# A change to a kernel

A Trainium2 kernel in raw Bass. Each change is traced through the code before it is run; then its result is given, and at the end why.

## The inputs

From the reference program:

~~~python
D_MODEL = 1024
BATCH = 1
SEQ = 256
DEPTH = 4
DEC_BATCH = 1
DEC_SEQ = 64
PAST_LEN = 128
CHUNK = 64
N_MIXERS = 3
N_A = (DEPTH + 2) // 3
N_B = (DEPTH + 1) // 3
N_C = DEPTH // 3
NORM_EPS = 1e-6
ROPE_THETA = 500000.0
Q_BLOCK = 128
A_HEADS = 16
A_HEAD_DIM = 64
A_KV_HEADS = 2
A_ROT = A_HEAD_DIM // 4
IDX_HEADS = 8
IDX_DIM = 64
IDX_ROT = IDX_DIM // 4
TOPK_MAX = 256
A_O_Q = A_HEADS * A_HEAD_DIM
A_O_K = A_O_Q + A_KV_HEADS * A_HEAD_DIM
A_O_V = A_O_K + A_KV_HEADS * A_HEAD_DIM
A_O_QI = A_O_V + IDX_HEADS * IDX_DIM
A_O_KI = A_O_QI + IDX_DIM
A_IN = A_O_KI + IDX_HEADS
B_HEAD_DIM = 64
B_HEADS = D_MODEL // B_HEAD_DIM
B_DECAY_LORA = 64
B_ICL_LORA = 64
B_GATE_LORA = 128
B_GN_EPS = 64e-5
C_HEADS = 16
C_NOPE = 64
C_ROPE = 32
C_V = 64
C_Q_RANK = 512
C_KV_RANK = 256
C_IN = C_Q_RANK + C_KV_RANK + C_ROPE
D_FF = 2816
CONV_W = 3
kernel_name = 'hybrid_dsa_rwkv7_mla_convffn_step'
F32 = jnp.float32
~~~

The reference program's inputs, by name, type and shape:

~~~text
x_prompt: float32 [1, 256, 1024]
x_sample: float32 [1, 64, 1024]
cache_a_k: float32 [2, 1, 128, 2, 64]
cache_a_v: float32 [2, 1, 128, 2, 64]
cache_a_idx: float32 [2, 1, 128, 64]
state_b_wkv: float32 [1, 1, 16, 64, 64]
state_b_shift: float32 [1, 1, 1024]
cache_c_latent: float32 [1, 1, 128, 256]
cache_c_rope: float32 [1, 1, 128, 32]
state_ffn_conv: float32 [4, 1, 2, 5632]
n_mix: float32 [4, 1024]
n_ffn: float32 [4, 1024]
n_final: float32 [1024]
a_w_in: float32 [2, 1024, 1864]
a_w_out: float32 [2, 1024, 1024]
b_mu: float32 [1, 6, 1024]
b_w_rkv: float32 [1, 3, 1024, 1024]
b_w0: float32 [1, 1024]
b_w1: float32 [1, 1024, 64]
b_w2: float32 [1, 64, 1024]
b_a0: float32 [1, 1024]
b_a1: float32 [1, 1024, 64]
b_a2: float32 [1, 64, 1024]
b_g1: float32 [1, 1024, 128]
b_g2: float32 [1, 128, 1024]
b_k_k: float32 [1, 1024]
b_k_a: float32 [1, 1024]
b_r_k: float32 [1, 16, 64]
b_ln_w: float32 [1, 1024]
b_ln_b: float32 [1, 1024]
b_w_out: float32 [1, 1024, 1024]
c_w_in: float32 [1, 1024, 800]
c_g_q: float32 [1, 512]
c_g_kv: float32 [1, 256]
c_w_uq: float32 [1, 512, 1536]
c_w_ukv: float32 [1, 256, 2048]
c_w_out: float32 [1, 1024, 1024]
f_w_up: float32 [4, 1024, 5632]
f_w_conv: float32 [4, 3, 5632]
f_b_conv: float32 [4, 5632]
f_w_down: float32 [4, 2816, 1024]
~~~

## The kernel

This version passes the check below. Parts that the changes do not touch are left out, as marked.

~~~python
from contextlib import ExitStack
import numpy as np
import concourse.bass as bass
from concourse import mybir
F32 = mybir.dt.float32
F32R = mybir.dt.float32r
ALU = mybir.AluOpType
ACT = mybir.ActivationFunctionType
D, KD = 1024, 8
SEQ, DEC, PAST = 256, 64, 128
T = DEC + SEQ
KEYS = PAST + T
DEPTH, DFF = 4, 2816
NF = DFF // 128
TG = T + 2
# ... lines 16 to 19 left out
REPLACED, INVALID, OFF = -3.3e38, -2.0e38, -1e30
# ... lines 21 to 25 left out
VOFF, _n = {}, 0
for _name, _rows in VECS:
    VOFF[_name] = _n
    _n += _rows
NVEC = _n
VGROUPS = -(-NVEC // 128)
# ... lines 32 to 40 left out
def constants():
# ... lines 42 to 56 left out
    def tables(rot):
        half = rot // 2
# ... lines 59 to 61 left out
    def rotate(rot, base, n, m):
        p = np.zeros((n, m), np.float32)
        half = rot // 2
# ... lines 65 to 114 left out
        self.layer = None
# ... lines 116 to 120 left out
def build(nc, i_, o_):
# ... lines 122 to 131 left out
    for layer in range(DEPTH):
# ... lines 133 to 169 left out
        for m, half in DOWN_ORDER:
# ... lines 171 to 180 left out
    with ExitStack() as ctx:
        base = [-(-nc.sbuf_base // 64) * 64]
        def at(name, shape, dt, offset):
            return nc.alloc_sbuf_tensor_at(name, shape, dt, offset=offset)
        def size(shape):
            b = 4
            for x in shape[1:]:
                b *= x
            return -(-b // 64) * 64
        def sb(name, shape, dt=F32):
            t = at(name, shape, dt, base[0])
            base[0] += size(shape)
            return t
        def sem(name):
            return ctx.enter_context(nc.semaphore(name))
        xT = sb("xT", [128, KD, T])
        con = sb("con", [128, NCONST])
        V = sb("V", [128, VGROUPS * 128])
        raw_at = base[0]
        raw = [sb(f"raw{j}", [128, SLOT]) for j in range(2)]
        hi = [sb(f"hi{j}", [128, SLOT], F32R) for j in range(2)]
        lo = [sb(f"lo{j}", [128, SLOT], F32R) for j in range(2)]
# ... lines 203 to 208 stand in the diff
        rms_at = base[0]
        rms = sb("rms", [128, T])
        rstd = sb("rstd", [128, T])
        xn = sb("xn", [128, 2, T])
# ... lines 213 to 215 left out
        def region(start):
            pos = [start]
            def take(name, shape, dt=F32):
                t = at(name, shape, dt, pos[0])
                pos[0] += size(shape)
# ... lines 221 to 230 left out
        xin = take("xin", [128, 3, D])
# ... lines 232 to 238 left out
        ust = take("ust", [128, 2, 2, 2 * NF])
# ... lines 240 to 247 left out
        PT = take("PT", [128, 1024])
# ... lines 249 to 267 left out
        SC = take("SC", [128, 576])
        SW = take("SW", [128, 576])
# ... lines 270 to 292 left out
        LATH, LATL = (take(nm, [128, 2, KEYS], F32R) for nm in ("LATH", "LATL"))
        take = region(over)
        HN = take("HN", [128, KD, T])
        XX = take("XX", [128, KD, T])
        AR = take("AR", [128, 2, KD, T])
        LW, R = AR[:, 0, :, :], AR[:, 1, :, :]
        MX = LW
        K = take("K", [128, KD, T])
        A = take("A", [128, KD, T])
        VV = take("VV", [128, KD, T])
        over_s = over + 7 * size([128, KD, T])
        take = region(over_s + size([128, KD, T]))
        G = take("G", [128, KD, T])
# ... lines 306 to 324 left out
        JJ = [at(f"JJ{par}", [128, 2, PAIRS, 2 * CHUNK], F32, spots[par][0]) for par in range(2)]
        KBt = [at(f"KBt{par}", [128, 2, PAIRS, CHUNK], F32, spots[par][1]) for par in range(2)]
        UV = [at(f"UV{par}", [128, 2, PAIRS, CHUNK], F32, spots[par][1] + 2 * PART_B) for par in range(2)]
        KB = at("KB", [128, PAIRS, 2 * CHUNK], F32, x_at + PART_B)
        SSi = chunk_parts("SSi", sq_at)
        RH, X1, DT, Z0, Z1 = (chunk_parts(nm, over + PART_B * z) for z, nm in enumerate(("RH", "X1", "DT", "Z0", "Z1")))
        HT = chunk_parts("HT", x_at)
# ... lines 332 to 339 left out
        psum = [ctx.enter_context(nc.psum_tensor(f"bank{b}", [128, 512], F32)) for b in range(8)]
        w_raw = [sem("w_raw0"), sem("w_raw1")]
        (w_hi, w_lo, mm_done, con_in, vec_in, x_in, cache_in, stored) = map(
            sem, "w_hi w_lo mm_done con_in vec_in x_in cache_in stored".split())
        (vt_ready, v_copied, xt_ready, x_done, sq_done, ssq_done, ms_done, rms_done, xn_done) = map(
            sem, "vt_ready v_copied xt_ready x_done sq_done ssq_done ms_done rms_done xn_done".split())
        (u_evac, c2_done, hist_done, ust_done, ffn_step, silu_done, g_done, ust_turned, ust_copied) = map(
            sem, "u_evac c2_done hist_done ust_done ffn_step silu_done g_done ust_turned ust_copied".split())
        (tile_evac, perm_done, cos_done, rope_done, turned, turned_in, rows_out, dots_done, relu_done, score_done,
         mask_done, mask_copied) = map(sem, ("tile_evac perm_done cos_done rope_done turned turned_in rows_out dots_done "
                                             "relu_done score_done mask_done mask_copied").split())
        (qk_done, max_done, exp_done, prob_done, pt_turned, pt_act, pt_dve, pv_done, oh_done, ol_done) = map(
            sem, "qk_done max_done exp_done prob_done pt_turned pt_act pt_dve pv_done oh_done ol_done".split())
        rows_turned = sem("rows_turned")
        (swap_done, dve_c, act_c, pool_c, pads_set, y_turned, y_copied, xh_done, rstd_done, u_raw, cosr_done, rows_scaled) = map(
            sem, "swap_done dve_c act_c pool_c pads_set y_turned y_copied xh_done rstd_done u_raw cosr_done rows_scaled".split())
        NORMS = [("in", 8)]
        for layer in range(DEPTH):
# ... lines 358 to 360 left out
        norm_base = np.cumsum([0] + [n for _, n in NORMS]).tolist()
        norm_of, k_ = {}, 1
        for layer in range(DEPTH):
# ... lines 364 to 369 left out
        norm_final = k_ - 1
        x_norms = [j for j, (_, n) in enumerate(NORMS) if n == 8]
        xs_of = {j: s for s, j in enumerate(x_norms)}
        class Chain:
            def __init__(self, eng, s):
                self.eng, self.s, self.n = eng, s, 0
            def __call__(self, ins):
                ins.then_inc(self.s, 1)
                self.n += 1
                self.eng.wait_ge(self.s, self.n)
        def gain(j, k):
            name, layer = j
            return vcol(name, layer * 8 + k if name != "n_final" else k)
        GAIN = {}
        for layer in range(DEPTH):
            GAIN[norm_of[layer, "mix"]] = ("n_mix", layer)
            GAIN[norm_of[layer, "ffn"]] = ("n_ffn", layer)
        GAIN[norm_final] = ("n_final", 0)
        TILES = ((0, 64), (64, 128), (192, 128))
        (mix_done, rkv_evac, lora_in, lora_mid, lora_act, lora_out, lora_evac, shift_set, shift_turned, shift_out) = map(
            sem, "mix_done rkv_evac lora_in lora_mid lora_act lora_out lora_evac shift_set shift_turned shift_out".split())
        (mx_done, lora_mix, mix_raw, mix_hi, cc_done, decay_done, kk_sq, hs_done, hs_root, hs_inv, fanned, kk_used, gain_done, keys_done, bonus_in, bonus_out) = map(
            sem, "mx_done lora_mix mix_raw mix_hi cc_done decay_done kk_sq hs_done hs_root hs_inv fanned kk_used gain_done keys_done bonus_in bonus_out".split())
# ... lines 393 to 398 stand in the diff
        PREP = ("J0", "J1", "J2", "J3", "T0", "T1", "vt0", "vt1")
        PE_ORDER = [(nm, 0) for nm in ("s0", "mT", "m") + PREP]
        for c in range(CHUNKS + 1):
# ... lines 402 to 445 left out
        def _(sp):
            sp.dma_start(con[:, :], i_["const"]).then_inc(con_in, 16)
            xs, xp = i_["x_sample"][0], i_["x_prompt"][0]
            sp.dma_start(xin[0:64, 0, :], xs).then_inc(x_in, 16)
            sp.dma_start(xin[:, 1, :], xp[0:128]).then_inc(x_in, 16)
            sp.dma_start(xin[:, 2, :], xp[128:256]).then_inc(x_in, 16)
# ... lines 452 to 456 left out
            def wait_free(n):
                if not isinstance(n, int) or n >= 2:
                    sp.wait_ge(w_hi, n - 1)
                    sp.wait_ge(w_lo, n - 1)
            n = 0
            while n < N:
                s = slabs[n]
                if s.kind == "up":
                    layer = s.layer
                    w = i_["f_w_up"][layer]
                    with sp.Fori(0, NF // 2) as i:
                        for j in range(2):
                            wait_free(i * 2 + (n + j))
                            dst = raw[(n + j) % 2][:, 0:2048].rearrange("p (k w) -> p k w", w=256)
                            for h in range(2):
                                src = w[:, bass.ds((i * 2 + j) * 128 + h * DFF, 128)].rearrange("(k p) n -> p k n", p=128)
                                sp.dma_start(dst[:, :, h * 128:h * 128 + 128], src).then_inc(w_raw[(n + j) % 2], 16)
                    n += NF
                else:
                    wait_free(n)
                    if s.kind == "out" and s.layer == 1 and s.idx == 0:
                        sp.wait_ge(rec_pe, PE_AT["q", CHUNKS - 1])
                        taken(sp, "p8", CHUNKS - 1)
                    if s.kind == "out" and s.layer == 1 and s.idx == 1:
# ... lines 481 to 486 stand in the diff
        for layer in range(DEPTH):
            R0[layer], E0[layer], Q0[layer], ROWS_BEFORE[layer] = r_, e_, q_, w_
            mixer = layer % 3
# ... lines 490 to 494 left out
        XN = {j: 8 * z for z, j in enumerate(j for j in x_norms if j != norm_of[1, "mix"])}
        def norm_next(layer):
            return norm_of[layer + 1, "mix"] if layer + 1 < DEPTH else norm_final
        LATE = {j for j in XN if j != norm_final}
        @block.gpsimd
        def _(pool):
            chain = Chain(pool, pool_c)
            stores = [0]
            def store(dst, src):
                pool.dma_start(dst, src).then_inc(stored, 16)
                stores[0] += 1
# ... lines 506 to 517 left out
            def squares(j, n_tiles=8):
                for k in range(n_tiles):
                    c = norm_base[j] + k + 1
                    pool.wait_ge(sq_done, c)
                    if k == 0:
                        if j:
                            pool.wait_ge(ms_done, j)
                        pool.tensor_copy(ssq[:, :], sq[:, (c - 1) % 2, :]).then_inc(ssq_done, 1)
                    else:
                        pool.wait_ge(ssq_done, c - 1)
                        pool.tensor_tensor(ssq[:, :], ssq[:, :], sq[:, (c - 1) % 2, :], ALU.add).then_inc(ssq_done, 1)
            squares(0)
            def split_lo(n, first, end):
# ... lines 531 to 533 left out
                for part in range(first, end):
                    c_ = slice(w_ * part, w_ * part + w_)
                    ins = pool.tensor_tensor(lo[n % 2][:, c_], raw[n % 2][:, c_], hi[n % 2][:, c_].bitcast(F32), ALU.subtract)
                if end == 4:
                    ins.then_inc(w_lo, 1)
            def rope(q, t_count, cos, sin, dst, rows=128):
# ... lines 540 to 542 left out
                c_, s_ = qcos[0:rows, q % 2, :], qsin[0:rows, q % 2, :]
                pool.tensor_tensor(c_, qraw[0:rows, q % 2, :], cos, ALU.mult).then_inc(cos_done, 1)
# ... lines 545 to 547 left out
                pool.tensor_tensor(dst, c_, s_, ALU.add).then_inc(rope_done, 1)
            def ffn(layer):
# ... lines 550 to 553 left out
                for j in range(2):
                    ins = pool.memset(upad[:, j, :, 66:68], 0.0)
                ins.then_inc(pads_set, 1)
                pool.wait_ge(rstd_done, norm_of[layer, "ffn"] + 1)
                def step(f, j, first):
                    if not first:
                        pool.wait_ge(ffn_step, (f + (F0 - 2)) * 6 + 4)
                    pool.tensor_copy(upad[:, j, :, 0:2], st[:, :, :, bass.ds(f, 1)].rearrange("p r h f -> p h (r f)")
                                     ).then_inc(hist_done, 1)
                    pool.wait_ge(u_raw, f + (F0 + 1))
                    for c, n_ in ((0, 64), (64, SEQ)):
                        cols_ = slice(c + 2 + 2 * (c > 0), c + 2 + 2 * (c > 0) + n_)
                        ins = pool.tensor_tensor(upad[:, j, :, cols_], upad[:, j, :, cols_],
                                                 rstd[:, c:c + n_].rearrange("p (o n) -> p o n", o=1).to_broadcast([128, 2, n_]), ALU.mult)
                    ins.then_inc(u_evac, 1)
                    pool.wait_ge(u_evac, f + (F0 + 1))
                    for seg, c in ((0, 64), (1, TG)):
                        ins = pool.tensor_copy(
                            ust[:, seg, :, :].rearrange("p r (h f) -> p h r f", h=2)[:, :, :, bass.ds(f, 1)].rearrange("p h r f -> p h (r f)"),
                            upad[:, j, :, c:c + 2])
                    ins.then_inc(ust_done, 1)
                for j in range(2):
                    step(j, j, True)
# ... lines 577 to 583 stand in the diff
                for dst, src in ((L1[:, :, 0:64], i_["b_w1"][0].rearrange("(k p) n -> p k n", p=128)),
                                 (L1[:, :, 64:128], i_["b_a1"][0].rearrange("(k p) n -> p k n", p=128)),
                                 (L1[:, :, 128:256], i_["b_g1"][0].rearrange("(k p) n -> p k n", p=128)),
                                 (L2[0:64, 0, :], i_["b_w2"][0]), (L2[64:128, 0, :], i_["b_a2"][0]), (L2[:, 1, :], i_["b_g2"][0])):
                    pool.dma_start(dst, src).then_inc(lora_in, 16)
                pool.wait_ge(shift_out, 1)
                for z, name in enumerate(("b_shift_sample", "b_shift_prompt")):
                    store(o_[name][0, 0].rearrange("(k q) -> k q", q=128), shot[8 * z:8 * z + 8, :])
                state = i_["state_b_wkv"][0, 0].rearrange("(q e) i j -> e i q j", e=2)
                for m in range(KD):
# ... lines 594 to 596 left out
                    chain(pool.tensor_tensor(K[:, m, :], K[:, m, :], sq[:, m % 2, :], ALU.mult))
# ... lines 598 to 658 left out
            for layer in range(DEPTH):
                mixer, inst = layer % 3, layer // 3
                if mixer == 0:
                    if inst:
                        pool.wait_ge(x_done, 8 * xs_of[norm_of[layer, "mix"]] + 8)
# ... lines 664 to 670 left out
                    pool.tensor_tensor(sinr[:, :], C("sin_a"), rstd[:, :], ALU.mult).then_inc(cosr_done, 1)
# ... lines 672 to 676 left out
                    for z, (c, n_) in enumerate(TILES):
# ... lines 678 to 684 left out
                        store(dst[2], KIo[0:n_, z, :])
# ... lines 686 to 694 left out
                    squares(norm_of[layer, "ffn"])
                elif mixer == 1:
                    pool_rwkv(layer)
                    squares(norm_of[layer, "ffn"])
                else:
                    pool_mla(layer)
                    squares(norm_of[layer, "ffn"])
                ffn(layer)
                pool.wait_ge(ust_copied, layer + 1)
# ... lines 704 to 712 stand in the diff
        def _(pe):
            ident, ones = C("ident"), C("ones")
            def ready(n):
# ... lines 716 to 719 left out
            def product(out, n, c0, xh, xl, m=128, start=True, stop=True, before=None):
                wh, wl = parts(n)
                kt = slabs[n].kt
                for k in range(kt):
# ... lines 724 to 728 left out
                    last = pe.matmul(out, b, xh(k), start=False, stop=(stop and k == kt - 1))
                last.then_inc(mm_done, 1)
            def x_ready(j):
                return lambda k: pe.wait_ge(xn_done, XN[j] + k + 1)
            def turn(out, in_):
                n_ = in_.shape[0]
                return pe.transpose(out, in_, ident[0:n_, 0:n_])
            def mean_square(j):
                pe.wait_ge(ssq_done, norm_base[j + 1])
                pe.matmul(psum[7][:, 0:T], ones, ssq[:, :], start=True, stop=True).then_inc(ms_done, 1)
            pe.wait_ge(con_in, 16)
            pe.wait_ge(vec_in, 16 * vec_loads[0])
            for g in range(VGROUPS):
# ... lines 742 to 744 left out
                turn(psum[2 + g % 2][:, 0:n_], vrows[0:n_, g, :]).then_inc(vt_ready, 1)
            pe.wait_ge(x_in, 48)
            for k in range(KD):
                if k >= 2:
                    pe.wait_ge(x_done, k - 1)
                for z, (c, n_) in enumerate(TILES):
                    last = turn(psum[k % 2][:, c:c + n_], xin[0:n_, z, k * 128:(k + 1) * 128])
                last.then_inc(xt_ready, 1)
            def qk(q, qt, kt_of, kdim):
# ... lines 754 to 759 left out
                for e in range(2):
                    last = pe.matmul(psum[5][64 * e:64 * e + 64, 0:192], qt(e)[:, 0:64], kt_of(e)[:, 0:192], start=True, stop=True)
                last.then_inc(qk_done, 1)
            def turn_probs(q):
# ... lines 764 to 774 left out
                turn(psum[7][0:64, 384:512], L[:, 896:960]).then_inc(pt_turned, 1)
            def values(q, vals):
# ... lines 777 to 790 left out
                for e in range(2):
                    vs = vals(e)[1]
                    last = pe.matmul(outs[e][:, 0:64], vs, PT[0:64, 896 + 64 * e:960 + 64 * e], start=False, stop=True,
                                     skip_group_check=True)
                last.then_inc(pv_done, 1)
            def mixer_out(layer, xh, xl, wait):
# ... lines 797 to 799 left out
                for m in range(KD):
# ... lines 801 to 803 left out
                    if m >= 2:
                        pe.wait_ge(x_done, xb + m - 1)
                    product(psum[4 + m % 2][:, 0:T], n, 128 * (m % 2), xh, xl)
            def ffn(layer):
                F0 = NF * layer
                u0, d0 = first_slab[layer, "up"], first_slab[layer, "down"]
                jn = norm_of[layer, "ffn"]
                def up(f, n, j, first, before=None):
                    pe.wait_ge(w_lo, f + (u0 + 1))
                    if not first:
                        pe.wait_ge(u_raw, f + (F0 - 1))
                    for h in range(2):
                        product(psum[2 * j + h][:, 0:T], n, 128 * h, lambda k: XH[:, k, :], lambda k: XL[:, k, :],
                                before=before if h == 0 else None)
                        if before and h == 0:
                            mean_square(jn)
                for j in range(2):
                    up(j, u0 + j, j, True, x_ready(jn) if j == 0 else None)
                with pe.Fori(1, NF // 2) as i:
                    for j in range(2):
                        up(i * 2 + j, u0 + j, j, False)
                xb = 8 * xs_of[norm_next(layer)]
                def down_half(n_ready, n, j, half, before=None):
# ... lines 827 to 837 stand in the diff
                pe.wait_ge(g_done, F0 + 21)
# ... lines 839 to 852 stand in the diff
                slab_of = [0, 0, 0, 1, 1, 2, 2, 3, 3] + [4 + j // 2 for j in range(8)]
                col_of = [0, 128, 136, 0, 128, 0, 128, 0, 128] + [128 * (j % 2) for j in range(8)]
                def project(t):
# ... lines 856 to 859 left out
                    product(psum[q_bank(t)][:, 0:T], n, col_of[t], lambda k: XH[:, k, :],
                            lambda k: XL[:, k, :], before=x_ready(jn) if t == 0 else None)
                    if t == 0:
                        mean_square(jn)
# ... lines 864 to 866 left out
                for g in range(2):
                    turn(psum[3][:, 128 * g:128 * g + 128], ck[:, g, :, :].rearrange("p u d -> p (u d)"))
                turn(psum[3][:, 256:384], ci[:, :, :].rearrange("p u d -> p (u d)")).then_inc(turned, 1)
                pe.wait_ge(rope_done, Rb + 3)
                pe.wait_ge(rows_scaled, inst + 1)
                for z, (c, n_) in enumerate(TILES):
# ... lines 873 to 877 left out
                    turn(b[0:n_, 320:448], WIf[:, c:c + n_]).then_inc(rows_turned, 1)
# ... lines 879 to 913 left out
            def pe_rwkv(layer):
# ... lines 915 to 918 left out
                for a in range(3):
                    r_ = (slice(0, 64), slice(64, 128), slice(0, 128))[a]
                    c_ = (slice(0, 64), slice(64, 128), slice(128, 256))[a]
                    for k in range(KD):
                        pe.wait_ge(lora_mix, KD * a + k + 1)
                        last = pe.matmul(psum[4 + a][r_, 0:T], L1[:, k, c_], (LW, A, K)[a][:, k, :], start=(k == 0), stop=(k == KD - 1))
# ... lines 925 to 980 left out
                def heads(name, c, lhs, rhs, opens=True, closes=True):
                    out = bank_free(name, c) if opens else bank_of(name, c)
                    for q in range(PAIRS):
                        for r_ in HALF:
                            last = pe.matmul(out[r_, col(q)], lhs[r_, q, :], rhs[r_, q, :], start=opens and (closes or q == 0),
                                             stop=closes, skip_group_check=True)
                    last.then_inc(rec_pe if closes else rec_begun, 1)
                def turn_heads(name, c, src):
                    out = bank_free(name, c)
                    for q in range(PAIRS):
                        for r_ in HALF:
                            last = pe.matmul(out[r_, col(q)], src[r_, q, :], ident[r_, r_], start=True, stop=True, skip_group_check=True)
# ... lines 993 to 998 left out
                def joint(c):
                    pe.wait_ge(kb_done, c + 1)
                    for g in range(2):
                        out = [bank_free(f"J{2 * g + e}", c) for e in range(2)]
                        for q in range(4 * g, 4 * g + 4):
                            for e, r_ in enumerate(HALF):
                                last = pe.matmul(out[e][:, 128 * (q % 4):128 * (q % 4) + 128].rearrange("p (a n) -> p a n", a=2),
# ... lines 1006 to 1009 left out
                def turns(c):
                    out = [bank_free(f"T{e}", c) for e in range(2)]
                    for q in range(PAIRS):
                        for e, r_ in enumerate(HALF):
                            last = pe.transpose(out[e][:, col(q)], KB[r_, q, :], ident[r_, r_])
# ... lines 1015 to 1017 left out
                    for q in range(PAIRS):
                        for e, r_ in enumerate(HALF):
                            last = pe.transpose(out[e][0:64, col(q)], VV[r_, q, 64 * c:64 * c + 64], ident[r_, r_])
                            if q == PAIRS - 1:
                                last.then_inc(rec_pe, 1)
                def right_values(c):
# ... lines 1024 to 1026 left out
                    for q in range(PAIRS):
                        for e, r_ in enumerate(HALF):
                            last = pe.matmul(out[r_, col(q)], JJ[par][0:64, e, q, 0:64], UV[par][0:64, e, q, :],
# ... lines 1030 to 1050 left out
                def state_and_rows(c):
# ... lines 1052 to 1056 left out
                    for q in range(PAIRS):
                        for e, r_ in enumerate(HALF):
                            last = pe.matmul(out[r_, col(q)], KBt[par][:, e, q, :], UV[par][:, e, q, :], start=True, stop=True,
                                             skip_group_check=True)
# ... lines 1061 to 1066 left out
                    for q in range(PAIRS):
                        for e, r_ in enumerate(HALF):
                            last = pe.matmul(out[r_, col(q)], JJ[par][:, e, q, 64:128], UV[par][:, e, q, :], start=(c == 1), stop=True,
                                             skip_group_check=True)
# ... lines 1071 to 1074 left out
                def rows_turn(c):
                    pe.wait_ge(y_normed, c + 1)
                    turn_heads("yt", c, YN)
# ... lines 1078 to 1143 left out
            def pe_mla(layer):
                s0, jn = first_slab[layer, "mix"], norm_of[layer, "mix"]
                E, Rb, Q = E0[layer], R0[layer], Q0[layer]
                def rows_turn():
                    pe.wait_ge(latf_done, 2)
                    pe.wait_ge(rope_done, Rb + 1)
                    pe.wait_ge(rms_done, norm_of[layer, "ckv"] + 1)
                    pe.wait_ge(mla_cached, 1)
                    for z, (c, n_) in enumerate(TILES):
                        b = psum[(7, 6, 4)[z]]
                        for k in range(2):
                            turn(b[0:n_, 128 * k:128 * k + 128], LATF[:, k, PAST + c:PAST + c + n_])
                        turn(b[0:n_, 256:352], KPE[:, c:c + n_]).then_inc(rows_turned, 1)
# ... lines 1157 to 1177 left out
                for j in range(2):
# ... lines 1179 to 1181 left out
                    for st, c in enumerate((0, 128, 192, 320)):
# ... lines 1183 to 1185 left out
                        for k in range(2):
# ... lines 1187 to 1189 left out
                            last = pe.matmul(b[:, 0:512], LATL[:, k, c:c + 128], vh, start=False, stop=(k == 1))
                        last.then_inc(mm_done, 1)
# ... lines 1192 to 1222 left out
                for p in range(PAIRS):
# ... lines 1224 to 1226 left out
                    def vals(e):
                        c = slice(64 * (2 * p + e), 64 * (2 * p + e) + 64)
# ... lines 1229 to 1231 left out
                        project(2 * p + 8)
                        project(2 * p + 9)
                mixer_out(layer, lambda k: OH[:, k, :], lambda k: OL[:, k, :], lambda: pe.wait_ge(ol_done, Q + PAIRS))
# ... lines 1235 to 1247 stand in the diff
            def split_hi(n, n_expr=None, raw_count=None):
                s_ = slabs[n]
                act.wait_ge(w_raw[n % 2], raw_after[n] if raw_count is None else raw_count)
# ... lines 1251 to 1256 left out
                act.activation(hi[n % 2][:, 0:w_], raw[n % 2][:, 0:w_], ACT.Copy).then_inc(w_hi, 1)
            def squares(j, src, count):
                for k in range(NORMS[j][1]):
                    square(j, k, src(k), count(k))
            def square(j, k, src, wait):
                wait()
                c = norm_base[j] + k + 1
                if c > 2:
                    act.wait_ge(ssq_done, c - 2)
                act.activation(sq[:, (c - 1) % 2, :], src, ACT.Square).then_inc(sq_done, 1)
            def root(j):
                act.wait_ge(ms_done, j + 1)
                n_ = 128.0 * NORMS[j][1]
                act.activation(rms[:, :], psum[7][:, 0:T], ACT.Sqrt, bias=eps_col, scale=1.0 / n_).then_inc(rms_done, 1)
            eps_col = C("eps")[:, 0:1]
            act.wait_ge(con_in, 16)
            for g in range(VGROUPS):
                n_ = min(128, NVEC - 128 * g)
                act.wait_ge(vt_ready, g + 1)
                act.copy(V[:, 128 * g:128 * g + n_], psum[2 + g % 2][:, 0:n_]).then_inc(v_copied, 1)
            for k in range(KD):
                square(0, k, xT[:, k, :], lambda: act.wait_ge(x_done, k + 1))
            split_hi(0)
            def exps(q):
                act.wait_ge(max_done, q + 1)
                for u, (a, b) in enumerate(UNITS):
                    ins = act.activation(LS(q)[:, a:b], LS(q)[:, a:b], ACT.Exp, scale=-1.0,
                                         bias=negmax[:, slot(q), u:u + 1], accum_out=sums[:, slot(q), u:u + 1])
                ins.then_inc(exp_done, 1)
            def pt_copy(q):
# ... lines 1287 to 1290 left out
                act.copy(PT[0:64, 896:1024], psum[7][0:64, 384:512]).then_inc(pt_act, 1)
            def out_hi(q, p):
                act.wait_ge(pv_done, q + 1)
                act.copy(OH[:, p, :], psum[2][:, 0:T]).then_inc(oh_done, 1)
            def mixer_out(layer):
                s0, j = first_slab[layer, "out"], norm_of[layer, "ffn"]
                xb = 8 * xs_of[j]
                for m in range(KD):
                    if m % 2 == 0:
                        split_hi(s0 + m // 2 + 1)
                    square(j, m, xT[:, m, :], lambda: act.wait_ge(x_done, xb + m + 1))
            def ffn(layer):
                F0 = NF * layer
                u0, d0 = first_slab[layer, "up"], first_slab[layer, "down"]
                jn = norm_next(layer)
# ... lines 1306 to 1312 left out
                def step(f, j, n_later, raw_count, mm_free, first, tile0):
# ... lines 1314 to 1317 left out
                    for h in range(2):
                        act.copy(upad[:, j, h, 2:66], ps[h][:, 0:64])
                        ins = act.copy(upad[:, j, h, 68:TG + 2], ps[h][:, 64:T])
                    ins.then_inc(u_raw, 1)
# ... lines 1322 to 1326 left out
                    w_ = VOFF["f_w_conv"] + (layer * 3 + 2) * 44
                    b_ = VOFF["f_b_conv"] + layer * 44
                    for h in range(2):
                        ins = act.activation(conv[:, j, h, :], upad[:, j, h, 2:TG + 2], ACT.Identity,
                                             scale=V[:, bass.ds(f + (w_ + NF * h), 1)], bias=V[:, bass.ds(f + (b_ + NF * h), 1)])
                    ins.then_inc(c2_done, 1)
# ... lines 1333 to 1335 left out
                with act.Fori(1, NF // 2 - 1) as i:
# ... lines 1337 to 1339 left out
                for j in range(2):
                    n = u0 + NF - 2 + j
                    step(NF - 2 + j, j, n + 2, raw_after[n + 2], done_after[n], False, False)
                split_hi(d0 + 2)
# ... lines 1344 to 1349 stand in the diff
                        if n > d0 + 3 and n < N:
                            split_hi(n, mm2 and mm2(half), raw2 and raw2(half))
                    c = m + norm_base[jn]
# ... lines 1353 to 1358 stand in the diff
                if layer:
# ... lines 1360 to 1365 stand in the diff
                             lambda half: (i - 1) * 32 + raw_after[d0 + 2 * (2 + j) + half + 1],
# ... lines 1367 to 1373 stand in the diff
                E, Rb, Q = E0[layer], R0[layer], Q0[layer]
                firsts = {0: 0, 3: 1, 5: 2, 7: 3, 11: 5, 13: 6}
                done = done_after[s0 - 1] if s0 else 0
                def evac(t):
# ... lines 1378 to 1384 left out
                    elif t == 4:
# ... lines 1386 to 1392 left out
                    act.copy(dst, psum[q_bank(t)][:, 0:T]).then_inc(tile_evac, 1)
                for t in range(9):
                    evac(t)
                for z, (c, n_) in enumerate(TILES):
# ... lines 1397 to 1401 left out
                    act.copy(WI[0:n_, z, :], b[0:n_, 440:448]).then_inc(rows_out, 1)
# ... lines 1403 to 1593 left out
            def act_mla(layer):
# ... lines 1595 to 1601 left out
                for t in range(7):
# ... lines 1603 to 1610 left out
                    if t == 3:
                        act.wait_ge(perm_done, 1)
                        act.copy(qraw[0:96, Rb % 2, :], psum[3][0:96, 0:T]).then_inc(placed, 1)
                        root(nkv)
                def rows_copy():
                    for z, (c, n_) in enumerate(TILES):
                        act.wait_ge(rows_turned, ROWS_BEFORE[layer] + z + 1)
                        b = psum[(7, 6, 4)[z]]
                        act.copy(lato[0:n_, z, :], b[0:n_, 0:256])
                        act.copy(ropeo[0:n_, z, :], b[0:n_, 256:352]).then_inc(rows_out, 1)
                    act.wait_ge(rstd_done, nkv + 1)
                    root(nq)
# ... lines 1623 to 1655 left out
                        if p in (0, 2):
                            split_hi(s0 + 8 + p // 2)
                        head(2 * p + 9)
                mixer_out(layer)
# ... lines 1660 to 1670 stand in the diff
            def split_lo(n, count=None):
                s_ = slabs[n]
                dve.wait_ge(w_hi, n + 1 if count is None else count)
# ... lines 1674 to 1676 left out
            def scale_of(j):
                dve.wait_ge(rms_done, j + 1)
                dve.reciprocal(rstd[:, :], rms[:, :]).then_inc(rstd_done, 1)
                dve.wait_ge(rstd_done, j + 1)
            def x_parts(j, k, c=None):
                c = k if c is None else c
                x, xh, xl = (t_[:, bass.ds(c, 1), :].rearrange("p o n -> p (o n)") for t_ in (xT, XH, XL))
                name, l_ = GAIN[j]
                g_ = V[:, bass.ds(c + (VOFF[name] + 8 * l_), 1)]
                dve.wait_ge(x_done, c + (8 * xs_of[j] + 1))
                dve.tensor_scalar(xh, x, g_, None, ALU.mult).then_inc(xh_done, 1)
                dve.wait_ge(xh_done, c + (XN[j] + 1))
                dve.scalar_tensor_tensor(out=xl, in0=x, scalar=g_, in1=xh.bitcast(F32), op0=ALU.mult, op1=ALU.subtract).then_inc(xn_done, 1)
            for k in range(KD):
                dve.wait_ge(xt_ready, k + 1)
                dve.tensor_copy(xT[:, k, :], psum[k % 2][:, 0:T]).then_inc(x_done, 1)
# ... lines 1693 to 1702 left out
            def maxima(q, masks, scale):
# ... lines 1704 to 1709 left out
                for u, (a, b) in enumerate(UNITS):
                    ins = dve.tensor_tensor_reduce(LS(q)[:, a:b], src[u], masks[u], -scale, 3.0e38, ALU.add, ALU.min,
                                                   negmax[:, slot(q), u:u + 1])
                ins.then_inc(max_done, 1)
            def probs(q):
                dve.wait_ge(exp_done, q + 1)
                chain(dve.reciprocal(rsum[:, slot(q), 0:5], sums[:, slot(q), 0:5]))
                for u, (a, b) in enumerate(UNITS):
                    ins = dve.tensor_scalar(LS(q)[:, a:b], LS(q)[:, a:b], rsum[:, slot(q), u:u + 1], None, ALU.mult)
                ins.then_inc(prob_done, 1)
# ... lines 1720 to 1727 left out
            def mixer_out(layer):
                s0 = first_slab[layer, "out"]
                for m in range(KD):
# ... lines 1731 to 1733 left out
                    dve.tensor_tensor(xT[:, m, :], xT[:, m, :], psum[4 + m % 2][:, 0:T], ALU.add).then_inc(x_done, 1)
                    x_parts(norm_of[layer, "ffn"], m)
            def ffn(layer):
# ... lines 1737 to 1765 left out
                with dve.Fori(1, NF // 2 - 1) as i:
# ... lines 1767 to 1772 left out
                jn = norm_next(layer)
                def down(m, k, hi_count, mm_count):
                    for half in range(2):
                        n = d0 + 2 * k + half + 1
                        if n > d0 + 3 and n < N:
                            split_lo(n, hi_count and hi_count(half))
                    dve.wait_ge(mm_done, mm_count)
                    x = xT[:, bass.ds(m, 1), :].rearrange("p o n -> p (o n)")
                    ps = psum[4 + k % 2]
                    dve.tensor_tensor(x[:, 0:64], x[:, 0:64], ps[:, 0:64], ALU.add)
# ... lines 1783 to 1788 stand in the diff
                with dve.Fori(1, KD // 2 - 1) as i:
                    for j in range(2):
                        down(i * 2 + j, 2 + j, lambda half: i * 4 + (d0 + 2 * j + half + 2),
                             i * 4 + (done_after[d0 + 2 * j + 1]))
                for m in (KD - 2, KD - 1):
                    down(m, m, None, done_after[d0 + 2 * m + 1])
            def dsa(layer):
# ... lines 1796 to 1798 left out
                for r in range(7):
                    if r in lo_at:
                        split_lo(s0 + lo_at[r])
                    if r == 0:
                        scale_of(norm_of[layer, "mix"])
                    if r == 4:
                        dve.wait_ge(tile_evac, E + 5)
                        dve.tensor_tensor(WIf[:, :], WIf[:, :], rstd[:, :], ALU.mult)
                        dve.tensor_tensor(VTf[:, :], VTf[:, :], rstd[:, :], ALU.mult).then_inc(rows_scaled, 1)
# ... lines 1808 to 1814 left out
                for h in range(8):
# ... lines 1816 to 1818 left out
                    for z, n_, a, b in parts:
                        w_ = WI[0:n_, wi_of[z], h:h + 1]
                        if h == 0:
                            ins = dve.tensor_scalar(SC[0:n_, a:b], relu[0:n_, 0, a:b], w_, None, ALU.mult)
                        else:
                            ins = dve.scalar_tensor_tensor(out=SC[0:n_, a:b], in0=relu[0:n_, h % 2, a:b], scalar=w_,
                                                           in1=SC[0:n_, a:b], op0=ALU.mult, op1=ALU.add)
                    ins.then_inc(score_done, 1)
# ... lines 1827 to 1830 left out
                for r in range(8):
                    live = parts if r < 6 else parts[:2]
                    for z, n_, a, b in live:
                        ins = dve.max(top8[0:n_, z, :], SW[0:n_, a:b])
                    chain(ins)
                    for z, n_, a, b in live:
                        ins = dve.match_replace(SW[0:n_, a:b], top8[0:n_, z, :], SW[0:n_, a:b], REPLACED)
# ... lines 1838 to 1864 left out
            def dve_rwkv(layer):
# ... lines 1866 to 1868 left out
                for k in range(KD):
                    ins = dve.scalar_tensor_tensor(out=HN[:, k, :], in0=xT[:, k, :], scalar=gain(GAIN[j], k), in1=rstd[:, :],
# ... lines 1871 to 2008 left out
                def gated_rows(c):
                    cols_ = slice(64 * c, 64 * c + 64)
                    ins = dve.tensor_tensor(YS[:, :, :], ready("yt", c), G[:, :, cols_], ALU.mult)
# ... lines 2012 to 2135 left out
                    out_lo(Q + p, p)
                    if p in (1, 3):
                        split_lo(s0 + 8 + p // 2)
                mixer_out(layer)
# ... lines 2140 to 2151 stand in the diff
          "c_w_in", "c_g_q", "c_g_kv", "c_w_uq", "c_w_ukv", "c_w_out", "f_w_up", "f_w_conv", "f_b_conv", "f_w_down"]
_OUTS = [("y_prompt", (1, 256, 1024)), ("y_sample", (1, 64, 1024)), ("a_k_prompt", (2, 1, 256, 2, 64)),
         ("a_k_sample", (2, 1, 64, 2, 64)), ("a_v_prompt", (2, 1, 256, 2, 64)), ("a_v_sample", (2, 1, 64, 2, 64)),
# ... lines 2155 to 2158 left out
def kernel(**inputs):
# ... lines 2160 to 2162 left out
    arrays, ins, outs = {}, {}, {}
    for name in _NAMES:
        a = np.ascontiguousarray(inputs[name])
        arrays[f"in_{name}"] = a
        ins[name] = nc.dram_tensor(f"in_{name}", a.shape, F32, kind="ExternalInput").ap()
    arrays["in_const"] = constants()
    ins["const"] = nc.dram_tensor("in_const", arrays["in_const"].shape, F32, kind="ExternalInput").ap()
    for name, shape in _OUTS:
        outs[name] = nc.dram_tensor(f"out_{name}", shape, F32, kind="ExternalOutput").ap()
# ... lines 2172 to 2174 left out
~~~

## The check

Each version is built for the chip and then run in the instruction-level simulator with its race detector on. The run must end, and the outputs must be finite and agree with the reference within bounds. A version can fail by a data race, a semaphore race, a deadlock, NaN or inf, wrong values, a read of memory that it has not written, or a refusal by the build. The simulator fills memory that was never written with NaN and refuses most reads of bytes that still belong to an earlier tile.

## Change 1, to the kernel above

~~~diff
--- before.py
+++ after.py
@@ -203,6 +203,9 @@
         x_at = base[0]
         XH = sb("XH", [128, KD, T], F32R)
         XL = sb("XL", [128, KD, T], F32R)
+        XG = at("XG", [128, 2, T], F32, x_at)
+        yrows = at("yrows", [128, 3, D], F32, x_at + size([128, 2, T]))
+        yscale = at("yscale", [128, 6], F32, x_at + size([128, 2, T]) + size([128, 3, D]))
         sq_at = base[0]
         sq = sb("sq", [128, 2, T])
         ssq = sb("ssq", [128, T])
@@ -393,6 +396,8 @@
         (state_in, rec_begun, rec_pe, rec_act, rec_dve, kb_done, p0_done, iqt_done, y_sq, y_var, y_root, y_normed, y_parts) = map(
             sem, "state_in rec_begun rec_pe rec_act rec_dve kb_done p0_done iqt_done y_sq y_var y_root y_normed y_parts".split())
         state_stored, gate_done = sem("state_stored"), sem("gate_done")
+        row_ms, row_rms, row_scale, y_scaled, y_sample_scaled, y_tail_scaled, y_stored = map(
+            sem, "row_ms row_rms row_scale y_scaled y_sample_scaled y_tail_scaled y_stored".split())
         (placed, cqn_done, lat_parts, mla_turned, mla_cached, kc_rope, latf_done) = map(
             sem, "placed cqn_done lat_parts mla_turned mla_cached kc_rope latf_done".split())
         CHUNKS = 5
@@ -481,6 +486,10 @@
                         taken(sp, "h", CHUNKS - 1)
                     load(n)
                     n += 1
+            for z, scaled in ((1, y_scaled), (2, y_tail_scaled), (0, y_sample_scaled)):
+                sp.wait_ge(scaled, 2)
+                sp.dma_start(o_["y_sample"][0] if z == 0 else o_["y_prompt"][0, 128 * (z - 1):128 * z], yrows[0:TILES[z][1], z, :]).then_inc(y_stored, 16)
+            sp.wait_ge(y_stored, 48)
         A_ROPE = (0, 1, 3, 5, 6, 7, 8, 9, 10, 11, 12, 13, 14, 15, 16)
         R0, E0, Q0, ROWS_BEFORE = {}, {}, {}, {}
         r_, e_, q_, w_ = 0, 0, 0, 0
@@ -577,7 +586,7 @@
                 with pool.Fori(1, NF // 2) as i:
                     for j in range(2):
                         step(i * 2 + j, j, False)
-                squares(norm_next(layer))
+                squares(norm_next(layer), 7 if norm_next(layer) == norm_final else 8)
             def pool_rwkv(layer):
                 s0 = first_slab[layer, "mix"]
                 pool.wait_ge(x_done, 8 * xs_of[norm_of[layer, "mix"]] + 8)
@@ -704,9 +713,6 @@
                 for z, name in enumerate(("ffn_sample", "ffn_prompt")):
                     store(o_[name][layer, 0].rearrange("r (c q) -> (r c) q", q=128), uout[0:88, z, :])
                 STORES_AT[layer + 1] = stores[0]
-            for z, (c, n_) in enumerate(TILES):
-                pool.wait_ge(y_copied, KD)
-                store(o_["y_sample"][0] if z == 0 else o_["y_prompt"][0, 128 * (z - 1):128 * z], xin[0:n_, z, :])
             pool.wait_ge(stored, 16 * stores[0])
             pool.wait_ge(state_stored, 32)
         @block.tensor
@@ -827,11 +833,32 @@
                     pe.wait_ge(w_lo, n_ready)
                     product(psum[4 + j][:, 0:TG], n, 0, lambda k: GH[:, 11 * half + k, :],
                             lambda k: GL[:, 11 * half + k, :], start=(half == 0), stop=(half == 1), before=before)
+                last = norm_next(layer) == norm_final
+                def rows_turn(m):
+                    pe.wait_ge(xn_done, XN[norm_final] + m + 1)
+                    if m >= 2:
+                        pe.wait_ge(y_copied, m - 1)
+                    for z, (c, n_) in enumerate(TILES):
+                        b = psum[3] if m == KD - 1 and z == 2 else psum[m % 2]
+                        ins = turn(b[0:n_, 128 * z:128 * z + 128], XG[:, m % 2, c:c + n_])
+                    ins.then_inc(y_turned, 1)
                 def down(m, j):
                     for half in range(2):
                         if half == 0:
                             pe.wait_ge(x_done, m + (xb - 1))
                         down_half(m * 2 + (d0 + half + 1), d0 + 2 * j + half, j, half)
+                        if half == 0 and last:
+                            rows_turn(m - 1)
+                def row_sums():
+                    spans = [slice(0, 128), slice(64, 192), slice(192, 320)]
+                    pe.wait_ge(ssq_done, norm_base[norm_final] + 7)
+                    for z, c in enumerate(spans):
+                        pe.matmul(psum[7][:, z:z + 1], ssq[:, c], ones[:, 0:1], start=(z == 0), stop=False, skip_group_check=True)
+                    pe.wait_ge(sq_done, norm_base[norm_final] + 8)
+                    for z, c in enumerate(spans):
+                        ins = pe.matmul(psum[7][:, z:z + 1], sq[:, (norm_base[norm_final] + 7) % 2, c], ones[:, 0:1], start=False, stop=True,
+                                        skip_group_check=True)
+                    ins.then_inc(row_ms, 1)
                 pe.wait_ge(g_done, F0 + 11)
                 down_half(d0 + 1, d0, 0, 0)
                 down_half(d0 + 2, d0 + 1, 1, 0)
@@ -839,14 +866,21 @@
                 down_half(d0 + 3, d0 + 2, 0, 1, lambda k: k == 10 and pe.wait_ge(g_done, F0 + 22))
                 pe.wait_ge(ust_done, F0 + NF)
                 for z in range(2):
-                    last = turn(psum[6][0:88, 128 * z:128 * z + 128], ust[:, z, :, :].rearrange("p r c -> p (r c)"))
-                last.then_inc(ust_turned, 1)
+                    ins = turn(psum[6][0:88, 128 * z:128 * z + 128], ust[:, z, :, :].rearrange("p r c -> p (r c)"))
+                ins.then_inc(ust_turned, 1)
                 down_half(d0 + 4, d0 + 3, 1, 1)
-                with pe.Fori(1, KD // 2) as i:
-                    for j in range(2):
-                        down(i * 2 + j, j)
-                if norm_next(layer) not in LATE:
-                    mean_square(norm_next(layer))
+                if last:
+                    rows_turn(0)
+                    for m in range(2, KD):
+                        down(m, m % 2)
+                    rows_turn(KD - 1)
+                    row_sums()
+                else:
+                    with pe.Fori(1, KD // 2) as i:
+                        for j in range(2):
+                            down(i * 2 + j, j)
+                    if norm_next(layer) not in LATE:
+                        mean_square(norm_next(layer))
             def dsa(layer):
                 inst, s0, jn = layer // 3, first_slab[layer, "mix"], norm_of[layer, "mix"]
                 E, Rb, Q = E0[layer], R0[layer], Q0[layer]
@@ -1235,13 +1269,6 @@
             for layer in range(DEPTH):
                 (dsa, pe_rwkv, pe_mla)[layer % 3](layer)
                 ffn(layer)
-            for k in range(KD):
-                pe.wait_ge(xn_done, XN[norm_final] + k + 1)
-                if k >= 2:
-                    pe.wait_ge(y_copied, k - 1)
-                for z, (c, n_) in enumerate(TILES):
-                    last = turn(psum[k % 2][0:n_, 128 * z:128 * z + 128], xn[:, k % 2, c:c + n_])
-                last.then_inc(y_turned, 1)
         @block.scalar
         def _(act):
             chain = Chain(act, act_c)
@@ -1344,6 +1371,12 @@
                 f_par[0] = 1
                 activate(NF)
                 xb = 8 * xs_of[jn]
+                last = jn == norm_final
+                def rows_copy(m, j):
+                    act.wait_ge(y_turned, m + 1)
+                    c_ = bass.ds(m * 128, 128)
+                    act.copy(yrows[0:64, 0, c_], psum[j][0:64, 0:128])
+                    act.copy(yrows[:, 1:3, c_], psum[j][:, 128:384].rearrange("p (z q) -> p z q", z=2)).then_inc(y_copied, 1)
                 def down(m, k, raw2, mm2, sq_wait):
                     for half in range(2):
                         n = d0 + 2 * k + half + 1
@@ -1353,6 +1386,8 @@
                     act.wait_ge(x_done, m + (xb + 1))
                     act.wait_ge(ssq_done, c - 1)
                     act.activation(sq[:, (norm_base[jn] + k) % 2, :], xT[:, bass.ds(m, 1), :].rearrange("p o n -> p (o n)"), ACT.Square).then_inc(sq_done, 1)
+                    if last and not isinstance(m, int):
+                        rows_copy(m + -1, 1 - k % 2)
                 split_hi(d0 + 3)
                 down(0, 0, None, None, None)
                 act.wait_ge(ust_turned, layer + 1)
@@ -1360,6 +1395,8 @@
                     act.wait_ge(stored, 16 * STORES_AT[layer])
                 act.copy(uout[0:88, :, :], psum[6][0:88, 0:256].rearrange("p (z q) -> p z q", z=2)).then_inc(ust_copied, 1)
                 down(1, 1, None, None, None)
+                if last:
+                    rows_copy(0, 0)
                 with act.Fori(1, KD // 2 - 1) as i:
                     for j in range(2):
                         down(i * 2 + j, 2 + j,
@@ -1367,7 +1404,18 @@
                              lambda half: (i - 1) * 4 + done_after[d0 + 2 * (2 + j) + half - 1], None)
                 for m in (KD - 2, KD - 1):
                     down(m, m, None, None, None)
-                if jn not in LATE:
+                    if last and m == KD - 2:
+                        rows_copy(KD - 3, 1)
+                        rows_copy(KD - 2, 0)
+                if last:
+                    act.wait_ge(row_ms, 1)
+                    act.activation(yscale[:, 0:3], psum[7][:, 0:3], ACT.Sqrt, bias=eps_col, scale=1.0 / D).then_inc(row_rms, 1)
+                    act.wait_ge(row_scale, 1)
+                    act.wait_ge(y_copied, KD - 1)
+                    act.activation(yrows[:, 2, 0:896], yrows[:, 2, 0:896], ACT.Copy, scale=yscale[:, 5:6]).then_inc(y_tail_scaled, 1)
+                    act.wait_ge(y_turned, KD)
+                    act.activation(yrows[:, 2, 896:D], psum[3][:, 256:384], ACT.Copy, scale=yscale[:, 5:6]).then_inc(y_tail_scaled, 1)
+                elif jn not in LATE:
                     root(jn)
             def dsa(layer):
                 inst, s0 = layer // 3, first_slab[layer, "mix"]
@@ -1660,11 +1708,6 @@
             for layer in range(DEPTH):
                 (dsa, act_rwkv, act_mla)[layer % 3](layer)
                 ffn(layer)
-            for k in range(KD):
-                act.wait_ge(y_turned, k + 1)
-                c_ = slice(128 * k, 128 * k + 128)
-                act.copy(xin[0:64, 0, c_], psum[k % 2][0:64, 0:128])
-                act.copy(xin[:, 1:3, c_], psum[k % 2][:, 128:384].rearrange("p (z q) -> p z q", z=2)).then_inc(y_copied, 1)
         @block.vector
         def _(dve):
             chain = Chain(dve, dve_c)
@@ -1783,6 +1826,12 @@
                     dve.tensor_tensor(x[:, 64:T], x[:, 64:T], ps[:, 66:TG], ALU.add).then_inc(x_done, 1)
                     if jn in LATE:
                         x_parts(jn, None, m)
+                    if jn == norm_final:
+                        if not (isinstance(m, int) and m < 2):
+                            dve.wait_ge(y_turned, m + -1)
+                        dve.wait_ge(x_done, m + (8 * xs_of[jn] + 1))
+                        g_ = V[:, bass.ds(m + VOFF["n_final"], 1)]
+                        dve.tensor_scalar(XG[:, k % 2, :], x, g_, None, ALU.mult).then_inc(xn_done, 1)
                 split_lo(d0 + 3)
                 for m in range(2):
                     down(m, m, None, done_after[d0 + 2 + m])
@@ -2140,12 +2189,15 @@
             for layer in range(DEPTH):
                 (dsa, dve_rwkv, dve_mla)[layer % 3](layer)
                 ffn(layer)
-            scale_of(norm_final)
-            for k in range(KD):
-                if k >= 2:
-                    dve.wait_ge(y_turned, k - 1)
-                dve.scalar_tensor_tensor(out=xn[:, k % 2, :], in0=xT[:, k, :], scalar=gain(GAIN[norm_final], k), in1=rstd[:, :],
-                                         op0=ALU.mult, op1=ALU.mult).then_inc(xn_done, 1)
+            dve.wait_ge(row_rms, 1)
+            dve.reciprocal(yscale[:, 3:6], yscale[:, 0:3]).then_inc(row_scale, 1)
+            dve.wait_ge(row_scale, 1)
+            dve.wait_ge(y_copied, KD - 1)
+            for z, n_, scaled in ((1, 128, y_scaled), (0, 64, y_sample_scaled)):
+                g_ = yscale[0:n_, 3 + z:4 + z]
+                dve.tensor_scalar(yrows[0:n_, z, 0:896], yrows[0:n_, z, 0:896], g_, None, ALU.mult).then_inc(scaled, 1)
+                dve.wait_ge(y_turned, KD)
+                dve.tensor_scalar(yrows[0:n_, z, 896:D], psum[1][0:n_, 128 * z:128 * z + 128], g_, None, ALU.mult).then_inc(scaled, 1)
 _NAMES = ["x_prompt", "x_sample", "cache_a_k", "cache_a_v", "cache_a_idx", "state_b_wkv", "state_b_shift", "cache_c_latent",
           "cache_c_rope", "state_ffn_conv", "n_mix", "n_ffn", "n_final", "a_w_in", "a_w_out", "b_mu", "b_w_rkv", "b_w0",
           "b_w1", "b_w2", "b_a0", "b_a1", "b_a2", "b_g1", "b_g2", "b_k_k", "b_k_a", "b_r_k", "b_ln_w", "b_ln_b", "b_w_out",
~~~

### Trace

1. The hunks, in order.
 - Allocation: XG, yrows and yscale laid over XH/XL at `x_at`.
 - Seven new semaphores.
 - SP: three output stores behind the `*_scaled` semaphores, then `y_stored`.
 - Pool ffn: final norm sums 7 tiles instead of 8. Pool tail: y stores from `xin` removed.
 - PE ffn: `rows_turn`, `row_sums`, last layer's down loop unrolled, `last` renamed `ins`. PE tail: final transposes removed.
 - ACT ffn: `rows_copy`, the row square root, scaling of tile 2. ACT tail: copies to `xin` removed.
 - DVE ffn: gained rows into XG, double buffered. DVE tail: `scale_of` and the full scaling replaced by reciprocal and scaling of tiles 1 and 0.

2. Space. XH and XL take 8·320·4 = 10240 bytes each, 20480 together. XG takes 2560, yrows 12288 and yscale 64, so 14912. All three lie inside XH/XL, and total space does not grow. Semaphores grow by seven; the printed names come to well under 256.

3. Are XH/XL still being read when overwritten? The last readers are layer 3's `up` products. DVE writes XG for m = 0 after `dve.wait_ge(mm_done, mm_count)` with `done_after[d0 + 2]`, a down product issued after all ups. The Trainium skill's TensorE page says matmuls start and complete in program order, so the ups have finished. ACT writes yrows only after `y_turned`, which is later on PE. The second accesses are covered as well.

4. XG slots. DVE writes `XG[:, k % 2, :]`; in the Fori m = 2i+j and k = 2+j, so parity agrees. For m = 2 it waits y_turned >= 1 (row 0 turned), for m = 5 it waits 4, for m = 7 it waits 6, meaning rows_turn(5). Each wait covers the previous reader of that slot. `m + -1` is needed only for m >= 2, and integers 0 and 1 skip it. Its read of the new x follows a wait on `x_done`. The gain column `m + VOFF["n_final"]` matches x_parts with l_ = 0.

5. Turn banks. rows_turn(m) uses psum[m % 2], waiting for y_copied >= m-1, hence row m-2 copied. Banks 0 to 3 served the ups, but PE waited on g_done F0+22 first, which follows all 22 evacuations. Row 7 waits y_copied >= 6, so row 5 has left bank 1; z = 2 goes to bank 3, columns 256:384, exactly what ACT reads, while DVE reads bank 1. Two readers of one bank at once are thereby avoided.

6. rows_copy count. Row 0 is copied after down(1). Fori m = 2..5 copies rows 1..4, with bank `1 - k % 2`: m = 2 gives bank 1 for row 1, m = 3 gives bank 0 for row 2. After down(6), rows 5 (bank 1) and 6 (bank 0). The total is 7 = KD-1, the value that DVE and ACT wait for.

7. Could ACT hang on rows_copy(6), placed before its own down(7)? It needs y_turned >= 7, that is rows_turn(6), which PE issues after half 0 of m = 7. That half uses slab d0+14, split in ACT's down(6) and DVE's down(6). rows_turn(6) needs xn_done of row 6, from DVE down(6), and y_copied >= 5, done at ACT m = 5. Nothing there needs slab d0+15, which ACT splits only in down(7). No cycle.

8. A middle trip, m = 4. PE half 0 uses slab d0+8, split in down(3). rows_turn(3) needs y_copied >= 2 (row 1, copied in ACT m = 2) and XG row 3, whose DVE wait is y_turned >= 2. PE half 1 needs slab d0+9, split at the start of ACT's and DVE's down(4). ACT rows_copy(3) then waits y_turned >= 4, already issued. First trip: rows_turn(0) needs only DVE down(0), which waits for slab d0+2, already on PE. The unrolled PE loop keeps the earlier slab indices, with j = m % 2.

9. Row sums. Pool adds tiles 0..6, reaching ssq_done base+7. ACT writes tile 7 to `sq[(base+7) % 2]` after ssq_done base+6, which frees tile 5's slot. PE waits base+7 for ssq, then sq_done base+8. Spans 0:128, 64:192 and 192:320 put tile z's tokens from partition 0. Does `start=(z == 0)` leave columns 1 and 2 right? The Trainium skill's PSUM page says first_mm clears the bank's bits over the quadrants written, and a later matmul overwrites where a bit is clear. Columns 1 and 2 are overwritten, then all three accumulate. Bank 7's last root read precedes this through rstd, u_evac and the downs.

10. Scale. ACT takes sqrt(sum/1024 + eps), matching `128.0 * 8`. DVE inverts into columns 3:6 and waits `row_scale`. Tiles 0, 1 and 2 use columns 3, 4 and 5. All 128 rows of yscale are written. A per-partition scale on a Copy ACTIVATE agrees with the ScalarE page's `func(scale * in + bias)` with a pointer operand.

11. Tail order. ACT scales yrows tile 2 after its own y_copied >= 7, so the same-engine dependency is waited. The z = 0 copy carries no increment, but the increment on the following ACT copy covers it on a strict FIFO queue. DVE works on tiles 1 and 0, disjoint from ACT. Both scale columns 0:896 in place and fill 896:1024 from PSUM after y_turned >= 8. Tile 0 touches only 64 partitions, and SP reads only 64.

12. Stores. Each `*_scaled` semaphore gets two increments from a single engine, and SP waits 2. y_stored is awaited only at 48, the full count of three DMAs. The removed Pool stores also leave `stores[0]`, so its final wait still adds up.

13. Removed waits. ms_done, rms_done and rstd_done are no longer raised for norm_final; their printed users for it are gone too. Layer 0 still takes `mean_square` and `root` through the else/elif branches. `xn_done` still gets eight increments for the final norm.

14. Weighing. Every suspicion closes in printed lines. The riskiest access is rows_turn/rows_copy interleaved with the slab pipeline, notably ACT's rows_copy(6) before down(7). It closes because rows_turn(6) sits after half 0 of m = 7, whose slab is already split. A pass is expected; the remaining doubt is the builder's view of the small grouped matmuls.

Verdict before the run: it passes the check (chance of passing: 88 in 100).

### Result

The version passed the check. It also gave the right result on a Trainium2 chip.

## Why change 1 passed

A near version failed with a data race:

~~~text
PsumBankConflict: PSUM bank conflict (core 0): DVE READ(bank1) and the earlier Activation READ(bank1) both use PSUM bank 1, partitions 0-31, and nothing orders them: the earlier instruction is Activation instruction #1461 and engine DVE is only synchronized with Activation instructions through #1459.
Prior Instruction I-13088 : ACT Activation wait:S[y_turned]>=8 out=[dt.float32@yrows_61_set+2944:[[3072, 128], [1, 128]]] in=[dt.float32@bank1_set+256:[[512, 128], [1, 128]], 0, dt.float32@yscale_62_set+5:[[6, 128], [1, 1]], 0] func=ActivationFunctionType.Copy  update:S[y_tail_scaled]++1
[cut]
~~~

From that version to this one (the hunks that bear on the fault; one other is left out):

~~~diff
--- before.py
+++ after.py
@@ -835,12 +835,13 @@
                             lambda k: GL[:, 11 * half + k, :], start=(half == 0), stop=(half == 1), before=before)
                 last = norm_next(layer) == norm_final
-                def rows_turn(m, j, first=False):
-                    pe.wait_ge(xn_done, m + (XN[norm_final] + 1))
-                    if not first:
-                        pe.wait_ge(y_copied, m + -1)
+                def rows_turn(m):
+                    pe.wait_ge(xn_done, XN[norm_final] + m + 1)
+                    if m >= 2:
+                        pe.wait_ge(y_copied, m - 1)
                     for z, (c, n_) in enumerate(TILES):
-                        ins = turn(psum[j][0:n_, 128 * z:128 * z + 128], XG[:, j, c:c + n_])
+                        b = psum[3] if m == KD - 1 and z == 2 else psum[m % 2]
+                        ins = turn(b[0:n_, 128 * z:128 * z + 128], XG[:, m % 2, c:c + n_])
                     ins.then_inc(y_turned, 1)
-                def down(m, j, first=False):
+                def down(m, j):
                     for half in range(2):
                         if half == 0:
@@ -870,15 +871,15 @@
                 down_half(d0 + 4, d0 + 3, 1, 1)
                 if last:
-                    rows_turn(0, 0, True)
-                    down(2, 0, True)
-                    down(3, 1)
-                with pe.Fori(2 if last else 1, KD // 2) as i:
-                    for j in range(2):
-                        down(i * 2 + j, j)
-                if last:
-                    rows_turn(KD - 1, 1)
+                    rows_turn(0)
+                    for m in range(2, KD):
+                        down(m, m % 2)
+                    rows_turn(KD - 1)
                     row_sums()
-                elif norm_next(layer) not in LATE:
-                    mean_square(norm_next(layer))
+                else:
+                    with pe.Fori(1, KD // 2) as i:
+                        for j in range(2):
+                            down(i * 2 + j, j)
+                    if norm_next(layer) not in LATE:
+                        mean_square(norm_next(layer))
             def dsa(layer):
                 inst, s0, jn = layer // 3, first_slab[layer, "mix"], norm_of[layer, "mix"]
@@ -1414,5 +1415,5 @@
                     act.activation(yrows[:, 2, 0:896], yrows[:, 2, 0:896], ACT.Copy, scale=yscale[:, 5:6]).then_inc(y_tail_scaled, 1)
                     act.wait_ge(y_turned, KD)
-                    act.activation(yrows[:, 2, 896:D], psum[1][:, 256:384], ACT.Copy, scale=yscale[:, 5:6]).then_inc(y_tail_scaled, 1)
+                    act.activation(yrows[:, 2, 896:D], psum[3][:, 256:384], ACT.Copy, scale=yscale[:, 5:6]).then_inc(y_tail_scaled, 1)
                 elif jn not in LATE:
                     root(jn)
~~~

The place most likely to break is the tail, where DVE and ACT both read the last transposed row block after `y_turned >= 8`, with no wait between those two reads. In the near version ACT read `psum[1][:, 256:384]` while DVE read `psum[1][0:n_, 128 * z:128 * z + 128]`. The message names both engines on bank 1; its ACT instruction is that one, with offset 256 and `yscale` column 5. DVE was synchronized only through #1459, not #1461.

Here `b = psum[3] if m == KD - 1 and z == 2 else psum[m % 2]` puts tile 2 of row 7 in bank 3, and ACT reads `psum[3][:, 256:384]`. Unrolling makes `m` a Python integer, so one `rows_turn` serves every row. Earlier ACT reads of bank 1 end with row 5, covered by DVE's `y_copied` wait at 7. Bank 3's earlier use by the up products is over, likely by `g_done`, whose increment is left out.

The rule is in the message and in the Trainium skill's PSUM page: two engines may not access one bank and quadrant at once, reads against reads included, whatever the columns. Whether the near version collides on a chip is not run. The passing version was right on the chip.

The trace in hindsight. Step 5 decided it: row 7's tile 2 goes to bank 3 "while DVE reads bank 1". The recounts agree: 14912 bytes of 20480, seven copies before the tail, `y_copied` at 6 for row 7, slab d0+14 split in down(6), and two increments on each scaled semaphore. Step 14 ranked the ACT copy of row 6 as riskiest, whereas the near version broke at step 5's place. Step 3 uses `done_after`, and step 5 uses the `g_done` increment, both left out. The pass settles step 14's doubt about the grouped matmuls in the build.

To carry over. When a tail is divided between ACT and DVE after one PE semaphore, list the PSUM bank each reads from then on. Disjoint columns, and two reads, still need an order between the engines or different banks (or quadrants).
